# A change to a kernel

A Trainium2 kernel in raw Bass for eight cores. Each change is traced through the code before it is run; then its result is given, and at the end why.

## The inputs

From the reference program:

~~~python
D_MODEL = 2048
BATCH = 2
SEQ = 8192
DEPTH = 1
HEAD_DIM = 64
N_Q_HEADS = 16
N_KV_HEADS = 2
Q_PER_KV = N_Q_HEADS // N_KV_HEADS
ATTN_WIDTH = N_Q_HEADS * HEAD_DIM
KV_WIDTH = N_KV_HEADS * HEAD_DIM
WINDOW = 128
BLOCK = 128
ROPE_THETA = 10000.0
CONV_WIDTH = D_MODEL - ATTN_WIDTH
SHORT_CONV_K = 3
MIX_WIDTH = ATTN_WIDTH + CONV_WIDTH
IN_WIDTH = ATTN_WIDTH + 2 * KV_WIDTH + 3 * CONV_WIDTH
D_FF = 5632
FFN_CONV_K = 3
LN_EPS = 1e-5
DEEPNORM_ALPHA = (2 * DEPTH) ** 0.25
DEEPNORM_BETA = (8 * DEPTH) ** -0.25
NEG_INF = -1e30
def setup_inputs(seed: int = 0) -> dict:
    key = jax.random.key(seed)
    ks = jax.random.split(key, 12)
    f32 = jnp.float32
    x = jax.random.normal(ks[0], (BATCH, SEQ, D_MODEL), f32)
    w_in = jax.random.normal(ks[1], (DEPTH, D_MODEL, IN_WIDTH), f32) * D_MODEL ** -0.5
    attn_sinks = jax.random.normal(ks[2], (DEPTH, N_Q_HEADS), f32) * 0.5
    short_conv_w = jax.random.normal(ks[3], (DEPTH, SHORT_CONV_K, CONV_WIDTH), f32) * SHORT_CONV_K ** -0.5
    w_out = jax.random.normal(ks[4], (DEPTH, MIX_WIDTH, D_MODEL), f32) * (MIX_WIDTH ** -0.5 * DEEPNORM_BETA)
    ln1_g = 1.0 + 0.02 * jax.random.normal(ks[5], (DEPTH, D_MODEL), f32)
    ln1_b = 0.02 * jax.random.normal(ks[6], (DEPTH, D_MODEL), f32)
    ffn_w_up = jax.random.normal(ks[7], (DEPTH, D_MODEL, 2 * D_FF), f32) * D_MODEL ** -0.5
    ffn_conv_w = jax.random.normal(ks[8], (DEPTH, FFN_CONV_K, 2 * D_FF), f32) * FFN_CONV_K ** -0.5
    ffn_w_down = jax.random.normal(ks[9], (DEPTH, D_FF, D_MODEL), f32) * (D_FF ** -0.5 * DEEPNORM_BETA)
    ln2_g = 1.0 + 0.02 * jax.random.normal(ks[10], (DEPTH, D_MODEL), f32)
    ln2_b = 0.02 * jax.random.normal(ks[11], (DEPTH, D_MODEL), f32)
    return {"x": x, "w_in": w_in, "attn_sinks": attn_sinks, "short_conv_w": short_conv_w,
            "w_out": w_out, "ln1_g": ln1_g, "ln1_b": ln1_b, "ffn_w_up": ffn_w_up,
            "ffn_conv_w": ffn_conv_w, "ffn_w_down": ffn_w_down, "ln2_g": ln2_g, "ln2_b": ln2_b}
~~~

## The kernel

This version passes the check below. Parts that the changes do not touch are left out, as marked.

~~~python
import contextlib
import numpy as np
import concourse.bass as bass
import concourse.mybir as mybir
from concourse.bass_utils import run_bass_kernel_spmd
F32 = mybir.dt.float32
BF16 = mybir.dt.bfloat16
U16 = mybir.dt.uint16
ALU = mybir.AluOpType
AF = mybir.ActivationFunctionType
AXX = mybir.AxisListType.X
ALL = (0, 1, 2, 3, 4, 5, 6, 7)
CONV = (0, 1, 2, 3)
SB, PTB, OB = ((4,), (5,)), (6,), (7,)
class Cfg:
    def __init__(self):
        self.D, self.KC, self.F = 2048, 16, 5632
        self.T, self.NU, self.NB = 1024, 2, 8
        self.NW, self.ND = 256, 8
        self.FCH, self.FQ, self.CQ = 44, 4, 11
        self.BATCH, self.SEQ, self.NCORES = 2, 8192, 8
        self.alpha = 2.0 ** 0.25
def tiles(a, b, step):
    out = []
    while a < b:
        n = min(step, b - a)
        out.append((a, n))
        a += n
    return out
class Signal:
    def __init__(self, sem, name, table, step=1):
        self.s, self.name, self.table, self.step, self.n = sem, name, table, step, 0
    def up(self, key=None):
        self.n += self.step
        if key is not None:
            self.table[self.name, key] = self.n
        return self.step
    def at(self, key):
        return self.table.get((self.name, key), self.step)
class Banks:
    def __init__(self, table):
        self.table, self.n, self.uses, self.turn = table, 0, [0] * 8, {}
    def take(self, key, among):
        r = self.turn.get(among, 0)
        self.turn[among] = r + 1
        b = among[r % len(among)]
        k = self.uses[b]
        self.uses[b] += 1
        self.table["bank", key] = (b, k)
        self.table["place", key] = self.n
        self.n += 1
        return b, k
    def of(self, key):
        return self.table.get(("bank", key), (0, 0))
    def place(self, key):
        return self.table.get(("place", key), 0)
def build_program(cfg):
    table = {}
    _build(cfg, table)
    return _build(cfg, table)
def _build(cfg, table):
    c = cfg
    D, KC, T, NU, NB, NW, ND = c.D, c.KC, c.T, c.NU, c.NB, c.NW, c.ND
    FCH, FQ, CQ = c.FCH, c.FQ, c.CQ
    XW = 256 + T
    MW = 2 + T
    HS = 4096
    NHS = 8
    HALO = NB
    nc = bass.Bass("TRN2", target_bir_lowering=False)
    def din(name, shape):
        return nc.dram_tensor(name, list(shape), F32, kind="ExternalInput").ap()
# ... lines 73 to 89 left out
    out_d = nc.dram_tensor("out", [NU, T, D], F32, kind="ExternalOutput").ap()
    RX, M, H, Z, G, RING, CONST = 41024, 32832, 16384, 65536, 16384, NHS * HS, 6144
    ARENA = RX + M + H + Z + G + RING + CONST
    assert ARENA <= 207 * 1024, ARENA
    es = contextlib.ExitStack()
    with es:
        arena = es.enter_context(nc.sbuf_tensor("arena", [128, ARENA // 4], F32))
        ps = es.enter_context(nc.psum_tensor("ps", [128, 8, 512], F32))
        def view(base, dtype, shape):
            esz = 2 if dtype == BF16 else 4
            n = int(np.prod(shape)) * esz
            ap = arena[:, base // 4:(base + n + 3) // 4]
            if dtype != F32:
                ap = ap.bitcast(dtype)
            if len(shape) == 2:
                ap = ap.rearrange("p (a b) -> p a b", a=shape[0])
            elif len(shape) == 3:
                ap = ap.rearrange("p (a b c) -> p a b c", a=shape[0], b=shape[1])
            return ap
        class Alloc:
            def __init__(self, base, size):
                self.cur, self.limit = base, base + size
            def get(self, dtype, shape):
                esz = 2 if dtype == BF16 else 4
                n = (int(np.prod(shape)) * esz + 3) // 4 * 4
                v = view(self.cur, dtype, shape)
                self.cur += n
                assert self.cur <= self.limit, ("region overflow", self.cur - self.limit)
                return v
        base, cur = {}, 0
# ... lines 120 to 123 left out
        x1T = view(base["RX"], BF16, [KC, MW])
        zh = view(base["RX"] + KC * MW * 2, F32, [D])[0:2]
        mixT = view(base["M"], BF16, [KC, MW])
        cosT = view(base["M"], F32, [XW])
        sinT = view(base["M"] + XW * 4, F32, [XW])
        ma = Alloc(base["M"], M)
        ubuf = ma.get(F32, [4, MW])
        acc_a = ma.get(F32, [T])
        acc_g = ma.get(F32, [T])
        hT = [ma.get(BF16, [T]) for _ in range(4)]
        hT += [view(base["H"] + 2 * T * i, BF16, [T]) for i in range(CQ - 4)]
        krot = view(base["H"], BF16, [XW])
        v = view(base["H"] + XW * 2, BF16, [NB + 2, 128])
        swp = [view(base["H"] + 8192 + 2048 * i, F32, [512]) for i in range(2)]
        rt0 = [view(base["H"] + 12288 + 2048 * i, F32, [512]) for i in range(2)]
        xb = [view(base["H"] + 4096 * i, BF16, [D]) for i in range(2)]
        xp = view(base["H"] + 8192, F32, [NB, NW])
        z = view(base["Z"], F32, [NB, D])
        za = Alloc(base["Z"], Z)
        qrot = za.get(BF16, [8, MW])
        assert za.cur <= base["Z"] + 3 * D * 4
        za.cur = base["Z"] + 3 * D * 4
        cs = [za.get(F32, [512]) for _ in range(2)]
        chbuf = [za.get(F32, [T + 4]) for _ in range(2)]
        cacc = [za.get(F32, [MW]) for _ in range(2)]
        prob = [za.get(BF16, [512]) for _ in range(3)]
        pdp = [za.get(BF16, [2, 512]) for _ in range(2)]
        ga = Alloc(base["G"], G)
        ln_g = ga.get(F32, [D])
        ln_b = ga.get(F32, [D])
# ... lines 154 to 168 left out
        rstd = ca.get(F32, [NB + 1])
        HALF = D // 2
# ... lines 171 to 177 left out
        def ring(slot, shape):
            return view(side[slot] if slot in side else base["RING"] + slot * HS, BF16, shape)
        def signal(name, step=1):
            return Signal(es.enter_context(nc.semaphore(name)), name, table, step)
        banks = Banks(table)
        full = [es.enter_context(nc.semaphore("ps_full%d" % b)) for b in range(8)]
        free = [es.enter_context(nc.semaphore("ps_free%d" % b)) for b in range(8)]
# ... lines 185 to 188 left out
        for i, at in enumerate((KC * MW * 2, 0, CQ * NW * 2, 2 * CQ * NW * 2)):
# ... lines 190 to 201 left out
        kept = signal("kept")
        carried = signal("carried")
        tapped = signal("tapped")
        conv_step = signal("conv_step")
        attn_step = signal("attn_step")
        expd = signal("expd")
        ln_step = signal("ln_step")
        sd_ready = signal("sd_ready")
        normed = signal("normed")
        scaled = signal("scaled")
        shifted = signal("shifted")
        x1_row = signal("x1_row")
        x1_halo = signal("x1_halo")
        ffn_step = signal("ffn_step")
        silu_done = signal("silu_done")
        h_done = signal("h_done")
        KT = [[(126, 258), (384, 256), (640, 256), (896, 384)], tiles(256, XW, 512)]
        QT = [[(254, 130), (384, 256), (640, 256), (896, 384)], tiles(256, XW, 512)]
        CT = [tiles(252, XW, 343), tiles(256, XW, 512)]
        BT = [tiles(254, XW, 342), tiles(256, XW, 512)]
        VG = [[(0, 3), (3, 2), (5, 2), (7, 3)], [(2, 4), (6, 4)]]
        FT = tiles(0, MW, 342)
        ROWS = [[HALO] + list(range(NB)), list(range(NB))]
        STEPS = [[(p, i) for p in range(4) for i in range(1 if u == 0 else 2, NB + 2)] for u in range(NU)]
        def queries(i):
            return (0, 2) if i == 1 else (2 + (i - 2) * 128, 128)
        def first_order(u):
            if u == 0:
                head = []
                for t in range(4):
                    head += [("k", 0, t), ("v", 0, t)] + [("q", j, t) for j in range(t)]
                    if t < 3:
                        head += [("q", t, k) for k in range(t + 1)]
            else:
                head = [(name, j, t) for t in range(2) for name, j in (("k", 0), ("v", 0), ("q", 0), ("q", 1))]
            return head + [("q", j, t) for j in range(2 if u else 3, 8) for t in range(len(QT[u]))]
        def conv_order(u):
# ... lines 239 to 254 left out
                s += 1
            return order
        def row_tail(rows, behind):
            order = [(n, r) for n in range(4) for r in rows]
            order += [(n, r) for r in rows[:2] for n in range(4, ND - 1)] + [(ND - 1, r) for r in rows[:2]]
            order += [(n, r) for r in rows[2:len(rows) - behind] for n in range(4, ND)]
            return order + [(n, r) for n in range(4, ND) for r in rows[len(rows) - behind:] if behind]
        def out_order(u):
            rows = ROWS[u]
            order = [("wo", n, r) for n, r in row_tail(rows, 2)]
            after = {}
            for k, r in enumerate(rows):
                after["wo", ND - 1, r] = [("scale", 0, r)]
                if k < len(rows) - 2:
                    after["wo", ND - 1, r] = ([("T", 0, rows[k - 2])] * (k > 1) + [("scale", 0, r)]
                                              + [("cast", 0, rows[k - 1])] * (k > 0))
            after["wo", 4, rows[-1]] = [("T", 0, rows[-4])]
            after["wo", 6, rows[-1]] = [("cast", 0, rows[-3])]
            return [x for item in order for x in [item] + after.get(item, [])]
        def up_order(u):
            order = [("up", 0, 0), ("T", 0, NB - 3), ("cast", 0, NB - 2), ("up", 1, 0), ("up", 0, 1), ("cast", 0, NB - 1),
                     ("up", 1, 1), ("T", 0, NB - 2), ("T", 0, NB - 1), ("up", 0, 2), ("up", 1, 2)]
            return order + [("up", ch, t) for ch in range(2, CQ) for t in range(len(FT))]
        def down_order(u, q):
            if q < FQ - 1:
                return [(n, r) for n in range(ND) for r in range(NB)]
            if u + 1 < NU:
                return row_tail(list(range(NB)), 2)
            order = [(0, r) for r in range(NB)] + [(n, r) for r in range(2) for n in range(1, 4)]
            order += [(n, r) for r in range(2) for n in range(4, ND)]
            return order + [(n, r) for r in range(2, NB) for n in range(1, ND)]
        def rows_of(t):
            t0, n = FT[t]
            return [r for r in range(NB) if 2 + r * 128 < t0 + n and 2 + (r + 1) * 128 > t0]
        def mix_rows(r):
            return (0, 2, 1) if r == HALO else (2 + 128 * r, 128, r + 2)
        def zrow(r):
            return zh if r == HALO else z[:, r, :]
        wplan, wlast, wseq = {}, {}, []
        pos = [0]
        def place(key, src, shape, halves, last_group):
            if halves == 2 and pos[0] % 2:
                pos[0] += 1
            slot = pos[0] % NHS
            pos[0] += halves
            wplan[key] = (slot, shape)
            wseq.append((key, src, [wlast[slot + i] for i in range(halves) if slot + i in wlast]))
            for i in range(halves):
                wlast[slot + i] = last_group
# ... lines 304 to 327 left out
        def landed(eng, key):
            b, k = banks.of(key)
            eng.wait_ge(full[b], k + 1)
            return b
        def taken(eng, key):
            b, k = banks.of(key)
            eng.wait_ge(free[b], k + 1)
        block = es.enter_context(nc.Block())
        @block.tensor
        def _(pe):
            def begin(key, among=ALL):
                b, k = banks.take(key, among)
                if k:
                    pe.wait_ge(free[b], k)
                return b
            def weights(key):
                slot, shape = wplan[key]
                pe.wait_ge(w_in_slot[slot].s, w_in_slot[slot].at(key))
                return ring(slot, shape)
            def chunk(b, w, src, t0, n):
                for kc in range(KC):
                    ins = pe.matmul(ps[:, b, 0:n], w[:, kc, :], src[:, kc, t0:t0 + n], start=(kc == 0), stop=(kc == KC - 1))
                ins.then_inc(full[b], 1)
            def scores(u, s):
                p, i = STEPS[u][s]
                q0, nq = queries(i)
                bs = [begin((u, "S", s, kv), SB[kv]) for kv in range(2)]
                for cj in range(2):
                    for kv in range(2):
# ... lines 357 to 362 left out
                        if cj == 1:
                            ins.then_inc(full[bs[kv]], 1)
            def turned(u, s):
                p, i = STEPS[u][s]
                nq = queries(i)[1]
                b = begin((u, "PT", s), PTB)
                pe.wait_ge(attn_step.s, attn_step.at((u, s, "prob")))
                pT = ps[:, b, :].bitcast(BF16)
                for g in range(4):
                    ins = pe.transpose(pT[:, g * nq:(g + 1) * nq], prob[s % 3][0:nq, g * 128:(g + 1) * 128], ident[0:nq, 0:nq])
                ins.then_inc(full[b], 1)
            def weighted(u, s):
                p, i = STEPS[u][s]
                nq = queries(i)[1]
                b = begin((u, "O", s), OB)
                taken(pe, (u, "PT", s))
                for kv in range(2):
                    p0 = 64 * kv
                    prev = vc[:, p0:p0 + 64] if u and i == 2 else v[:, i - 1, p0:p0 + 64]
                    pe.matmul(ps[p0:p0 + 64, b, 0:2 * nq], v[:, i, p0:p0 + 64], pdp[s % 2][:, 0, 2 * nq * kv:2 * nq * (kv + 1)],
                              start=True, stop=False)
                    ins = pe.matmul(ps[p0:p0 + 64, b, 0:2 * nq], prev, pdp[s % 2][:, 1, 2 * nq * kv:2 * nq * (kv + 1)],
                                    start=False, stop=True)
                ins.then_inc(full[b], 1)
            def row_turned(u, r):
                nr = 2 if r == HALO else 128
                pe.wait_ge(x1_row.s, x1_row.at((u, r)))
                for k in range(2):
                    b = begin((u, "x1T", r, k))
                    pT = ps[:, b, :].bitcast(BF16)
                    for j in range(8):
                        kc = 8 * k + j
                        ins = pe.transpose(pT[:, j * nr:(j + 1) * nr], xb[ROWS[u].index(r) % 2][0:nr, kc * 128:(kc + 1) * 128],
                                           ident[0:nr, 0:nr])
                    ins.then_inc(full[b], 1)
            def up(u, ch, t):
                t0, n = FT[t]
                if ch < 2:
                    if u:
                        pe.wait_ge(x1_halo.s, 1)
                    for r in rows_of(t) + ([] if u else [HALO]):
                        for k in range(2):
                            taken(pe, (u, "x1T", r, k))
                for h in range(2):
                    chunk(begin((u, "up", ch, t, h)), weights((u, "up", ch, h)), x1T, t0, n)
            for u in range(NU):
                for kind, j, t in first_order(u):
                    if kind == "k":
                        for i in range(4):
                            pe.wait_ge(x_in[t][i].s, x_in[t][i].at(u))
                        chunk(begin((u, "k", t)), weights((u, "k")), xT, KT[u][t][0], KT[u][t][1])
                    elif kind == "q":
                        chunk(begin((u, "q", j, t)), weights((u, "q", j)), xT, QT[u][t][0], QT[u][t][1])
                    else:
                        w = weights((u, "v"))
                        if u == 0 and t == 0:
                            pe.wait_ge(set_up.s, set_up.at("xzero"))
                        k0, nk = VG[u][t]
                        b = begin((u, "v", t))
                        for i in range(nk):
                            for kc in range(KC):
                                ins = pe.matmul(ps[:, b, i * 128:(i + 1) * 128], xT[:, kc, (k0 + i) * 128:(k0 + i + 1) * 128],
                                                w[:, kc, :], start=(kc == 0), stop=(kc == KC - 1))
                        ins.then_inc(full[b], 1)
                if u == 0:
                    for i in (4, 5, 6, 7, 8):
                        pe.wait_ge(const_in[i].s, 16)
                ns = len(STEPS[u])
                for kind, a, t in conv_order(u):
# ... lines 432 to 465 left out
                for q in range(FQ):
# ... lines 467 to 484 left out
                    for n, r in down_order(u, q)[NB:]:
                        w = weights((u, "dn", q, n))
                        b = begin((u, "dn", q, n, r))
                        for cq in range(CQ):
                            ins = pe.matmul(ps[:, b, 0:NW], hT[cq][:, r * 128:(r + 1) * 128], w[:, cq, :], start=(cq == 0),
                                            stop=(cq == CQ - 1))
                        ins.then_inc(full[b], 1)
        @block.scalar
        def _(act):
            rope_no = [0]
            def swap(u, name, n):
                k = rope_no[0]
                rope_no[0] += 1
                if k >= 2:
                    act.wait_ge(rot.s, k - 1)
                b = landed(act, (u,) + name)
                for d0, s0 in ((0, 32), (32, 0), (64, 96), (96, 64)):
                    ins = act.activation(out=swp[k % 2][d0:d0 + 32, 0:n], in_=ps[s0:s0 + 32, b, 0:n], func=AF.Copy)
                ins.then_inc(swapped.s, swapped.up((u,) + name))
            def exps(u, s):
                p, i = STEPS[u][s]
# ... lines 506 to 509 left out
                for g in range(4):
# ... lines 511 to 513 left out
                    if cj == 1:
                        ins.then_inc(free[b], 1)
                act.activation(out=aesc[sl][0:nq, :], in_=asc[sl][0:nq, :], func=AF.Exp).then_inc(expd.s, expd.up((u, s)))
            def attn_out(u, s):
                p, i = STEPS[u][s]
                q0, nq = queries(i)
                b = landed(act, (u, "O", s))
                act.activation(out=mixT[:, 2 * p:2 * p + 2, q0:q0 + nq], in_=ps[:, b, 0:2 * nq].rearrange("p (a b) -> p a b", a=2),
                               func=AF.Copy).then_inc(free[b], 1)
            def root(u, key, r):
                nr = 2 if r == HALO else 128
                act.wait_ge(ln_step.s, ln_step.at((key, r, "mv")))
                act.activation(out=rstd[0:nr, r:r + 1], in_=mv[0:nr, r, 1:2], func=AF.Sqrt, bias=eps[0:nr, :]).then_inc(
                    sd_ready.s, sd_ready.up((key, r)))
            def scale(u, key, r):
                nr = 2 if r == HALO else 128
                act.wait_ge(ln_step.s, ln_step.at((key, r, "rs")))
                act.wait_ge(scaled.s, scaled.at((key, r)))
                act.activation(out=zrow(r), in_=zrow(r), func=AF.Copy, scale=rstd[0:nr, r:r + 1]).then_inc(
                    normed.s, normed.up((key, r)))
            def row_cast(u, r):
                k = ROWS[u].index(r)
                nr = 2 if r == HALO else 128
                if k >= 2:
                    landed(act, (u, "x1T", ROWS[u][k - 2], 1))
                act.wait_ge(shifted.s, shifted.at(((u, 1), r)))
                act.activation(out=xb[k % 2][0:nr, :], in_=zrow(r), func=AF.Copy).then_inc(x1_row.s, x1_row.up((u, r)))
            def row_back(u, r):
                for k in range(2):
                    b = landed(act, (u, "x1T", r, k))
                    pT = ps[:, b, :].bitcast(BF16)
                    if r == HALO:
                        ins = act.activation(out=x1T[:, 8 * k:8 * k + 8, 0:2], in_=pT[:, 0:16].rearrange("p (a b) -> p a b", a=8),
                                             func=AF.Copy, scale=flag)
                    else:
                        ins = act.activation(out=x1T[:, 8 * k:8 * k + 8, 2 + 128 * r:130 + 128 * r],
                                             in_=pT[:, 0:1024].rearrange("p (a b) -> p a b", a=8), func=AF.Copy)
                    ins.then_inc(free[b], 1)
            def up(u, ch, t):
                t0, n = FT[t]
                if t == 0 and ch >= 2:
                    act.wait_ge(h_done.s, h_done.at((u, ch - 2)))
                for h in range(2):
                    b = landed(act, (u, "up", ch, t, h))
                    act.activation(out=ubuf[:, 2 * (ch % 2) + h, t0:t0 + n], in_=ps[:, b, 0:n], func=AF.Copy).then_inc(free[b], 1)
                if t == len(FT) - 1:
                    act.wait_ge(ffn_step.s, ffn_step.at((u, ch, 0, 0)))
                    act.activation(out=acc_a, in_=acc_a, func=AF.Silu).then_inc(silu_done.s, silu_done.up((u, ch)))
            act.wait_ge(const_in[3].s, 16)
            act.wait_ge(set_up.s, set_up.at("eps"))
            for u in range(NU):
                for kind, j, t in first_order(u):
# ... lines 566 to 569 left out
                    else:
                        k0, nk = VG[u][t]
                        b = landed(act, (u, "v", t))
                        act.activation(out=v[:, k0:k0 + nk, :], in_=ps[:, b, 0:nk * 128].rearrange("p (a b) -> p a b", a=nk),
                                       func=AF.Copy).then_inc(free[b], 1)
                if u:
                    for i in range(NB):
                        act.wait_ge(out_sent[i].s, out_sent[i].at(u - 1))
                ns = len(STEPS[u])
                for kind, a, t in conv_order(u):
# ... lines 580 to 584 left out
                    elif kind == "C":
                        k = a * len(CT[u]) + t
                        if u and t == 0:
                            if a >= 2:
                                act.wait_ge(conv_step.s, conv_step.at((u, a - 2, 0)))
                            act.activation(out=chbuf[a % 2][:, 2:4], in_=convc[:, a, :], func=AF.Copy).then_inc(
                                carried.s, carried.up((u, a)))
                        if k >= 2:
                            taken(act, (u, "H", (k - 2) // len(CT[u]), (k - 2) % len(CT[u])))
                        b = landed(act, (u, "C", a, t))
                        n = CT[u][t][1]
                        act.activation(out=cs[k % 2][:, 0:n], in_=ps[:, b, 0:n], func=AF.Copy).then_inc(free[b], 1)
                    elif kind == "H" and t == len(CT[u]) - 1:
                        taken(act, (u, "H", a, t))
                        if u:
                            act.wait_ge(carried.s, carried.at((u, a)))
                        else:
                            act.activation(out=convc[:, a, :], in_=chbuf[a % 2][:, T + 2:T + 4], func=AF.Copy).then_inc(
                                kept.s, kept.up(("conv", a)))
                        if a >= 2:
                            taken(act, (u, "B", a - 2, len(BT[u]) - 1))
                        c0 = 2 if u else 0
                        act.activation(out=cacc[a % 2][:, c0:MW], in_=chbuf[a % 2][:, c0 + 2:MW + 2], func=AF.Copy,
                                       scale=scw[:, 3 * a + 2:3 * a + 3]).then_inc(tapped.s, tapped.up((u, a)))
                if u == 0:
                    act.activation(out=kc_, in_=krot[:, (NB + 1) * 128:(NB + 2) * 128], func=AF.Copy)
                    act.activation(out=vc, in_=v[:, NB + 1, :], func=AF.Copy).then_inc(kept.s, kept.up("kv"))
                if u:
                    landed(act, (u, "wo", 0, 0))
                    act.wait_ge(kept.s, kept.at("x1"))
                    act.activation(out=x1T[:, :, 0:2], in_=x1c, func=AF.Copy).then_inc(x1_halo.s, x1_halo.up(u))
                for kind, n, r in out_order(u):
                    if kind == "wo" and n == ND - 1:
                        root(u, (u, 1), r)
                    elif kind == "scale":
                        scale(u, (u, 1), r)
                    elif kind == "cast":
                        row_cast(u, r)
                    elif kind == "T":
                        row_back(u, r)
                for kind, ch, t in up_order(u):
                    if kind == "up":
                        up(u, ch, t)
                    elif kind == "cast":
                        row_cast(u, t)
                    else:
                        row_back(u, t)
                        if u == 0 and t == NB - 1:
                            for k in range(2):
                                taken(act, (u, "x1T", t, k))
                            act.activation(out=x1c, in_=x1T[:, :, T:T + 2], func=AF.Copy).then_inc(kept.s, kept.up("x1"))
                for q in range(1, FQ):
                    for ch in range(q * CQ, (q + 1) * CQ):
                        for t in range(len(FT)):
                            up(u, ch, t)
                for n, r in down_order(u, FQ - 1):
                    if n == ND - 1:
# ... lines 642 to 645 left out
        def _(dve):
            rope_no = [0]
            def rope(u, name, t0, n):
                k = rope_no[0]
                rope_no[0] += 1
                key = (u,) + name
                if k >= 2:
                    dve.wait_ge(rot.s, k - 1)
                dve.wait_ge(swapped.s, swapped.at(key))
                b = banks.of(key)[0]
                dve.tensor_tensor(out=rt0[k % 2][:, 0:n], in0=ps[:, b, 0:n], in1=cosT[:, t0:t0 + n], op=ALU.mult).then_inc(free[b], 1)
                dve.tensor_tensor(out=swp[k % 2][:, 0:n], in0=swp[k % 2][:, 0:n], in1=sinT[:, t0:t0 + n], op=ALU.mult).then_inc(
                    rope_step.s, rope_step.up(key))
            def merged(u, s):
# ... lines 660 to 680 left out
            def probabilities(u, s):
# ... lines 682 to 690 left out
                for g in range(4):
                    pg = prob[s % 3][0:nq, g * 128:(g + 1) * 128]
                    ins = dve.tensor_scalar(out=pg, in0=pg, scalar1=arden[sl][0:nq, g:g + 1], scalar2=None, op0=ALU.mult)
                ins.then_inc(attn_step.s, attn_step.up((u, s, "prob")))
            def split(u, s):
                p, i = STEPS[u][s]
                nq = queries(i)[1]
                b = landed(dve, (u, "PT", s))
                pT = ps[:, b, :].bitcast(BF16)[:, 0:4 * nq].rearrange("p (a b) -> p a b", a=4)
                for k, m in ((0, mTd), (1, mTp)):
                    ins = dve.tensor_tensor(out=pdp[s % 2][:, k, 0:4 * nq].rearrange("p (a b) -> p a b", a=4), in0=pT,
                                            in1=m[:, 128 - nq:128].unsqueeze(1).broadcast_to([128, 4, nq]), op=ALU.mult)
                ins.then_inc(free[b], 1)
            def moments(u, key, r):
                nr = 2 if r == HALO else 128
                dve.wait_ge(ln_step.s, ln_step.at((key, r, "bn", ND - 1)))
                dve.bn_aggr(out=mv[0:nr, r, :], in_=st[0:nr, r, :, :].rearrange("p a b -> p (a b)")).then_inc(
                    ln_step.s, ln_step.up((key, r, "mv")))
            def gain(u, key, r):
                nr = 2 if r == HALO else 128
                dve.wait_ge(ln_step.s, ln_step.at((key, r, "mv")))
                dve.scalar_tensor_tensor(out=zrow(r), in0=zrow(r), scalar=mv[0:nr, r, 0:1], in1=ln_g[0:nr, :], op0=ALU.subtract,
                                         op1=ALU.mult).then_inc(scaled.s, scaled.up((key, r)))
                dve.wait_ge(sd_ready.s, sd_ready.at((key, r)))
                dve.reciprocal(out=rstd[0:nr, r:r + 1], in_=rstd[0:nr, r:r + 1]).then_inc(ln_step.s, ln_step.up((key, r, "rs")))
            def last_row(key, r):
                parts = [z[:, r, h * HALF:(h + 1) * HALF] for h in range(2)]
                dve.wait_ge(ln_step.s, ln_step.at((key, r, "mv")))
                for h in range(2):
                    dve.scalar_tensor_tensor(out=parts[h], in0=parts[h], scalar=mv[:, r, 0:1], in1=ln_g[:, h * HALF:(h + 1) * HALF],
                                             op0=ALU.subtract, op1=ALU.mult).then_inc(scaled.s, scaled.up((key, r, h)))
                dve.wait_ge(sd_ready.s, sd_ready.at((key, r)))
                dve.reciprocal(out=rstd[:, r:r + 1], in_=rstd[:, r:r + 1]).then_inc(ln_step.s, ln_step.up((key, r, "rs")))
                dve.wait_ge(ln_step.s, ln_step.at((key, r, "rs")))
                for h in range(2):
                    dve.wait_ge(scaled.s, scaled.at((key, r, h)))
                    dve.scalar_tensor_tensor(out=parts[h], in0=parts[h], scalar=rstd[:, r:r + 1], in1=ln_b[:, h * HALF:(h + 1) * HALF],
                                             op0=ALU.mult, op1=ALU.add).then_inc(finished.s, finished.up(h))
            def statistics(u, key, r, n, group):
                nr = 2 if r == HALO else 128
                taken(dve, group)
                dve.bn_stats(out=st[0:nr, r, n, :], in_=zrow(r)[:, n * NW:(n + 1) * NW]).then_inc(
                    ln_step.s, ln_step.up((key, r, "bn", n)))
            dve.memset(eps, 1e-5).then_inc(set_up.s, set_up.up("eps"))
            dve.memset(krot[:, 0:126], 0.0)
            dve.memset(xT[:, :, 0:126], 0.0).then_inc(set_up.s, set_up.up("xzero"))
            for u in range(NU):
                for i in range(2):
                    dve.wait_ge(tab_in[i].s, tab_in[i].at(u))
                for kind, j, t in first_order(u):
                    if kind == "k":
# ... lines 742 to 744 left out
                if u == 0:
                    for i in (0, 1, 2, 3, 5):
                        dve.wait_ge(const_in[i].s, 16)
                    dve.tensor_scalar(out=nsink, in0=sinkp, scalar1=-1.0, scalar2=None, op0=ALU.mult).then_inc(set_up.s, set_up.up("nsink"))
                    dve.tensor_scalar(out=negb, in0=flag, scalar1=-1.0, scalar2=1e30, op0=ALU.add, op1=ALU.mult).then_inc(
                        set_up.s, set_up.up("negb"))
                    dve.wait_ge(set_up.s, set_up.at("negb"))
                    dve.tensor_scalar(out=maskF, in0=sel, scalar1=negb, scalar2=None, op0=ALU.mult).then_inc(set_up.s, set_up.up("maskF"))
                dve.wait_ge(set_up.s, set_up.at("maskF"))
                ns = len(STEPS[u])
                for kind, a, t in conv_order(u):
# ... lines 756 to 762 left out
                    elif kind == "H":
# ... lines 764 to 772 left out
                        if t == len(CT[u]) - 1:
                            c0 = 2 if u else 0
                            dve.wait_ge(tapped.s, tapped.at((u, a)))
                            dve.scalar_tensor_tensor(out=ca[:, c0:MW], in0=cb[:, c0 + 1:MW + 1], scalar=scw[:, 3 * a + 1:3 * a + 2],
                                                     in1=ca[:, c0:MW], op0=ALU.mult, op1=ALU.add).then_inc(
                                conv_step.s, conv_step.up((u, a, 1)))
                            dve.wait_ge(conv_step.s, conv_step.at((u, a, 1)))
                            dve.scalar_tensor_tensor(out=ca[:, c0:MW], in0=cb[:, c0:MW], scalar=scw[:, 3 * a:3 * a + 1],
                                                     in1=ca[:, c0:MW], op0=ALU.mult, op1=ALU.add).then_inc(
                                conv_step.s, conv_step.up((u, a, 0)))
                    elif kind == "B":
# ... lines 784 to 787 left out
                        dve.tensor_tensor(out=mixT[:, 8 + a, t0 - 254:t0 - 254 + n], in0=ps[:, b, 0:n],
                                          in1=cacc[a % 2][:, t0 - 254:t0 - 254 + n], op=ALU.mult).then_inc(free[b], 1)
                dve.wait_ge(xp_in.s, xp_in.at(u))
                if u == 0:
# ... lines 792 to 795 left out
                for kind, n, r in out_order(u):
                    if kind != "wo":
                        continue
                    nr = 2 if r == HALO else 128
                    if n and r != HALO:
                        dve.wait_ge(z_in[n].s, z_in[n].at(u))
                    b = landed(dve, (u, "wo", n, r))
                    zs = zrow(r)[:, n * NW:(n + 1) * NW]
                    src = xp[:, r, :] if n == 0 and r != HALO else zs
                    dve.scalar_tensor_tensor(out=zs, in0=src, scalar=c.alpha, in1=ps[0:nr, b, 0:NW], op0=ALU.mult,
                                             op1=ALU.add).then_inc(free[b], 1)
                    statistics(u, key, r, n, (u, "wo", n, r))
                    if n == ND - 1:
                        moments(u, key, r)
                        gain(u, key, r)
                for q in range(FQ):
                    for cq in range(CQ):
                        ch = q * CQ + cq
                        if ch:
                            dve.wait_ge(h_done.s, h_done.at((u, ch - 1)))
                        for h, acc in ((0, acc_a), (1, acc_g)):
                            w0, w1, w2 = (fcw[:, 6 * ch + 3 * h + k:6 * ch + 3 * h + k + 1] for k in range(3))
                            ub = ubuf[:, 2 * (ch % 2) + h, :]
                            for t in range(len(FT)):
                                taken(dve, (u, "up", ch, t, h))
                            dve.tensor_scalar(out=acc, in0=ub[:, 2:2 + T], scalar1=w2, scalar2=None, op0=ALU.mult).then_inc(
                                ffn_step.s, ffn_step.up((u, ch, h, 2)))
                            dve.wait_ge(ffn_step.s, ffn_step.at((u, ch, h, 2)))
                            dve.scalar_tensor_tensor(out=acc, in0=ub[:, 1:1 + T], scalar=w1, in1=acc, op0=ALU.mult,
                                                     op1=ALU.add).then_inc(ffn_step.s, ffn_step.up((u, ch, h, 1)))
                            dve.wait_ge(ffn_step.s, ffn_step.at((u, ch, h, 1)))
                            dve.scalar_tensor_tensor(out=acc, in0=ub[:, 0:T], scalar=w0, in1=acc, op0=ALU.mult,
                                                     op1=ALU.add).then_inc(ffn_step.s, ffn_step.up((u, ch, h, 0)))
                        if q:
                            landed(dve, (u, "dn", q - 1, ND - 1, NB - 1))
                        dve.wait_ge(silu_done.s, silu_done.at((u, ch)))
                        dve.wait_ge(ffn_step.s, ffn_step.at((u, ch, 1, 0)))
                        dve.tensor_tensor(out=hT[cq], in0=acc_a, in1=acc_g, op=ALU.mult).then_inc(h_done.s, h_done.up((u, ch)))
                    if q == FQ - 1:
                        for i in range(2):
                            dve.wait_ge(lnp_in[i].s, lnp_in[i].at((u, 2)))
                    key = (u, 2)
                    for n, r in down_order(u, q):
                        b = landed(dve, (u, "dn", q, n, r))
                        zs = z[:, r, n * NW:(n + 1) * NW]
                        if q == 0:
                            dve.scalar_tensor_tensor(out=zs, in0=zs, scalar=c.alpha, in1=ps[:, b, 0:NW],
                                                     op0=ALU.mult, op1=ALU.add).then_inc(free[b], 1)
                        else:
                            taken(dve, (u, "dn", q - 1, n, r))
                            dve.tensor_tensor(out=zs, in0=zs, in1=ps[:, b, 0:NW], op=ALU.add).then_inc(free[b], 1)
                        if q == FQ - 1:
                            statistics(u, key, r, n, (u, "dn", q, n, r))
                            if n == ND - 1:
# ... lines 850 to 855 left out
        def _(pool):
# ... lines 857 to 859 left out
            def load_x(u, t, i):
                t0, n = KT[u][t]
                s0 = t0 - (256 if u else 126)
                src = (x1_d if u else x0_d)[:, 4 * i:4 * i + 4, s0:s0 + n]
                pool.dma_start(out=xT[:, 4 * i:4 * i + 4, t0:t0 + n], in_=src).then_inc(x_in[t][i].s, x_in[t][i].up(u))
            def load_next():
                key, src, before = wseq[seq[0]]
                seq[0] += 1
                slot, shape = wplan[key]
                for last_group in before:
                    landed(pool, last_group)
                pool.dma_start(out=ring(slot, shape), in_=src).then_inc(w_in_slot[slot].s, w_in_slot[slot].up(key))
            def feed(group):
                while seq[0] < len(wseq) and max([0] + [banks.place(k) for k in wseq[seq[0]][2]]) <= banks.place(group):
                    load_next()
            def rope_sum(u, name, dst, n):
                k = rope_no[0]
                rope_no[0] += 1
                key = (u,) + name
                feed(key)
                pool.wait_ge(rope_step.s, rope_step.at(key))
                taken(pool, key)
                pool.tensor_tensor(out=dst, in0=rt0[k % 2][:, 0:n], in1=swp[k % 2][:, 0:n], op=ALU.add).then_inc(rot.s, rot.up(key))
            def shift(u, key, r, group):
                nr = 2 if r == HALO else 128
                feed(group)
                pool.wait_ge(normed.s, normed.at((key, r)))
                pool.tensor_tensor(out=zrow(r), in0=zrow(r), in1=ln_b[0:nr, :], op=ALU.add).then_inc(shifted.s, shifted.up((key, r)))
            for t, weights_first in enumerate((1, 2, 1, 1)):
                for _ in range(weights_first):
# ... lines 890 to 896 left out
            for u in range(NU):
                if u:
                    for i in range(3):
                        pool.wait_ge(out_sent[i].s, out_sent[i].at(u - 1))
                for kind, j, t in first_order(u):
                    if kind == "k":
                        t0, n = KT[u][t]
                        rope_sum(u, ("k", t), krot[:, t0:t0 + n], n)
                    elif kind == "q":
                        t0, n = QT[u][t]
                        rope_sum(u, ("q", j, t), qrot[:, j, t0 - 254:t0 - 254 + n], n)
                for i in range(2):
                    pool.wait_ge(lnp_in[i].s, lnp_in[i].at((u, 1)))
                for kind, n, r in out_order(u):
                    if kind == "wo" and n == ND - 1:
                        shift(u, (u, 1), r, (u, "wo", 5, NB - 1) if r == NB - 3 else (u, "wo", n, r))
                feed((u, "up", FCH - 1, len(FT) - 1, 1))
                if u + 1 < NU:
                    landed(pool, (u, "up", FCH - 1, len(FT) - 1, 1))
                    for k2 in range(KC // 2):
                        if 2 <= k2 < 6:
                            feed((u, "dn", FQ - 1, k2 - 2, NB - 1))
                        load_x(u + 1, k2 // 4, k2 % 4)
                for i in range(2):
                    pool.wait_ge(lnp_in[i].s, lnp_in[i].at((u, 2)))
                for n, r in down_order(u, FQ - 1):
                    if n == ND - 1 and (u + 1 < NU or r < NB - 1):
                        shift(u, (u, 2), r, (u, "dn", FQ - 1, 5, NB - 1) if r == NB - 3 and u + 1 < NU else (u, "dn", FQ - 1, n, r))
        @block.sync
        def _(sp):
            for u in range(NU):
# ... lines 928 to 938 left out
                if u:
                    for r in range(NB):
                        sp.wait_ge(shifted.s, shifted.at(((u - 1, 2), r)))
                        sp.dma_start(out=out_d[u - 1, r * 128:(r + 1) * 128, :], in_=z[:, r, :]).then_inc(
                            out_sent[r].s, out_sent[r].up(u - 1))
                sp.dma_start(out=ln_g, in_=ln_d[0]).then_inc(lnp_in[0].s, lnp_in[0].up((u, 1)))
                sp.dma_start(out=ln_b, in_=ln_d[1]).then_inc(lnp_in[1].s, lnp_in[1].up((u, 1)))
                x_rows = xtm_d[u].rearrange("(r p) d -> p r d", p=128)
                sp.wait_ge(rot.s, rot.at((u, "q", 7, len(QT[u]) - 1)))
# ... lines 948 to 970 left out
def _win_cols():
    i = np.arange(64)
    cols = [1024 + np.arange(128), 1152 + np.arange(128)]
    for j in range(8):
        cols.append(np.concatenate([j * 64 + i, (j + 8) * 64 + i]))
    for cc in range(8):
        for base in (2304, 3328, 1280):
            cols.append(base + cc * 128 + np.arange(128))
    return cols
def make_in_maps(cfg, x, w_in, attn_sinks, short_conv_w, w_out, ln1_g, ln1_b, ffn_w_up, ffn_conv_w, ffn_w_down,
                 ln2_g, ln2_b):
    c = cfg
    D, KC, T, NU = c.D, c.KC, c.T, c.NU
# ... lines 984 to 1012 left out
    for core in range(c.NCORES):
# ... lines 1014 to 1020 left out
        for u in range(NU):
# ... lines 1022 to 1024 left out
            cosT[u] = np.tile(cs_, (4, 1))
# ... lines 1026 to 1035 left out
def run(cfg, **inputs):
    nc = build_program(cfg)
    in_maps = make_in_maps(cfg, **inputs)
    res = run_bass_kernel_spmd(nc, in_maps, core_ids=list(range(cfg.NCORES)))
    c = cfg
    cps = c.NCORES // c.BATCH
    out = np.zeros((c.BATCH, c.SEQ, c.D), np.float32)
    for core in range(c.NCORES):
        b, r = core // cps, core % cps
        o = np.asarray(res.results[core]["out"]).reshape(c.NU * c.T, c.D)
        out[b, r * c.NU * c.T:(r + 1) * c.NU * c.T] = o
    return out
def kernel(x, w_in, attn_sinks, short_conv_w, w_out, ln1_g, ln1_b, ffn_w_up, ffn_conv_w, ffn_w_down, ln2_g, ln2_b):
    cfg = Cfg()
    return run(cfg, x=x, w_in=w_in, attn_sinks=attn_sinks, short_conv_w=short_conv_w, w_out=w_out, ln1_g=ln1_g,
               ln1_b=ln1_b, ffn_w_up=ffn_w_up, ffn_conv_w=ffn_conv_w, ffn_w_down=ffn_w_down, ln2_g=ln2_g, ln2_b=ln2_b)
~~~

## The check

Each version is built for the chip and then run in the instruction-level simulator with its race detector on. The run must end, and the outputs must be finite and agree with the reference within bounds. A version can fail by a data race, a semaphore race, a deadlock, NaN or inf, wrong values, a read of memory that it has not written, or a refusal by the build. The simulator fills memory that was never written with NaN and refuses most reads of bytes that still belong to an earlier tile.

## Change 1, to the kernel above

~~~diff
--- before.py
+++ after.py
@@ -136,7 +136,7 @@
         v = view(base["H"] + XW * 2, BF16, [NB + 2, 128])
         swp = [view(base["H"] + 8192 + 2048 * i, F32, [512]) for i in range(2)]
         rt0 = [view(base["H"] + 12288 + 2048 * i, F32, [512]) for i in range(2)]
-        xb = [view(base["H"] + 4096 * i, BF16, [D]) for i in range(2)]
+        xb = [view(base["H"] + 4096 * i, BF16, [D]) for i in range(4)]
         xp = view(base["H"] + 8192, F32, [NB, NW])
         z = view(base["Z"], F32, [NB, D])
         za = Alloc(base["Z"], Z)
@@ -211,6 +211,7 @@
         scaled = signal("scaled")
         shifted = signal("shifted")
         x1_row = signal("x1_row")
+        x1_late = signal("x1_late")
         x1_halo = signal("x1_halo")
         ffn_step = signal("ffn_step")
         silu_done = signal("silu_done")
@@ -222,6 +223,7 @@
         VG = [[(0, 3), (3, 2), (5, 2), (7, 3)], [(2, 4), (6, 4)]]
         FT = tiles(0, MW, 342)
         ROWS = [[HALO] + list(range(NB)), list(range(NB))]
+        LATE = (NB - 2, NB - 1)
         STEPS = [[(p, i) for p in range(4) for i in range(1 if u == 0 else 2, NB + 2)] for u in range(NU)]
         def queries(i):
             return (0, 2) if i == 1 else (2 + (i - 2) * 128, 128)
@@ -264,16 +266,15 @@
             order = [("wo", n, r) for n, r in row_tail(rows, 2)]
             after = {}
             for k, r in enumerate(rows):
-                after["wo", ND - 1, r] = [("scale", 0, r)]
                 if k < len(rows) - 2:
-                    after["wo", ND - 1, r] = ([("T", 0, rows[k - 2])] * (k > 1) + [("scale", 0, r)]
+                    after["wo", ND - 1, r] = ([("T", 0, rows[k - 3])] * (k > 2) + [("scale", 0, r)]
                                               + [("cast", 0, rows[k - 1])] * (k > 0))
-            after["wo", 4, rows[-1]] = [("T", 0, rows[-4])]
-            after["wo", 6, rows[-1]] = [("cast", 0, rows[-3])]
+            after["wo", 4, rows[-1]] = [("T", 0, rows[-5])]
+            after["wo", 6, rows[-1]] = [("cast", 0, rows[-3]), ("T", 0, rows[-4])]
             return [x for item in order for x in [item] + after.get(item, [])]
         def up_order(u):
-            order = [("up", 0, 0), ("T", 0, NB - 3), ("cast", 0, NB - 2), ("up", 1, 0), ("up", 0, 1), ("cast", 0, NB - 1),
-                     ("up", 1, 1), ("T", 0, NB - 2), ("T", 0, NB - 1), ("up", 0, 2), ("up", 1, 2)]
+            order = [("up", 0, 0), ("T", 0, NB - 3), ("up", 1, 0), ("T", 0, NB - 2), ("up", 0, 1), ("scale", 0, NB - 2),
+                     ("T", 0, NB - 1), ("up", 1, 1), ("scale", 0, NB - 1), ("up", 0, 2), ("up", 1, 2)]
             return order + [("up", ch, t) for ch in range(2, CQ) for t in range(len(FT))]
         def down_order(u, q):
             if q < FQ - 1:
@@ -386,13 +387,16 @@
                 ins.then_inc(full[b], 1)
             def row_turned(u, r):
                 nr = 2 if r == HALO else 128
-                pe.wait_ge(x1_row.s, x1_row.at((u, r)))
+                if r in LATE:
+                    pe.wait_ge(x1_late.s, x1_late.at((u, r)))
+                else:
+                    pe.wait_ge(x1_row.s, x1_row.at((u, r)))
                 for k in range(2):
                     b = begin((u, "x1T", r, k))
                     pT = ps[:, b, :].bitcast(BF16)
                     for j in range(8):
                         kc = 8 * k + j
-                        ins = pe.transpose(pT[:, j * nr:(j + 1) * nr], xb[ROWS[u].index(r) % 2][0:nr, kc * 128:(kc + 1) * 128],
+                        ins = pe.transpose(pT[:, j * nr:(j + 1) * nr], xb[ROWS[u].index(r) % 4][0:nr, kc * 128:(kc + 1) * 128],
                                            ident[0:nr, 0:nr])
                     ins.then_inc(full[b], 1)
             def up(u, ch, t):
@@ -527,17 +531,22 @@
                     sd_ready.s, sd_ready.up((key, r)))
             def scale(u, key, r):
                 nr = 2 if r == HALO else 128
-                act.wait_ge(ln_step.s, ln_step.at((key, r, "rs")))
-                act.wait_ge(scaled.s, scaled.at((key, r)))
+                if key[1] == 1 and r in LATE:
+                    act.wait_ge(x1_late.s, x1_late.at((u, r)))
+                else:
+                    act.wait_ge(ln_step.s, ln_step.at((key, r, "rs")))
+                    act.wait_ge(scaled.s, scaled.at((key, r)))
                 act.activation(out=zrow(r), in_=zrow(r), func=AF.Copy, scale=rstd[0:nr, r:r + 1]).then_inc(
                     normed.s, normed.up((key, r)))
             def row_cast(u, r):
                 k = ROWS[u].index(r)
                 nr = 2 if r == HALO else 128
-                if k >= 2:
-                    landed(act, (u, "x1T", ROWS[u][k - 2], 1))
+                if k >= 4:
+                    landed(act, (u, "x1T", ROWS[u][k - 4], 1))
+                elif k >= 2:
+                    taken(act, (u, "wo", 0, NB - 1))
                 act.wait_ge(shifted.s, shifted.at(((u, 1), r)))
-                act.activation(out=xb[k % 2][0:nr, :], in_=zrow(r), func=AF.Copy).then_inc(x1_row.s, x1_row.up((u, r)))
+                act.activation(out=xb[k % 4][0:nr, :], in_=zrow(r), func=AF.Copy).then_inc(x1_row.s, x1_row.up((u, r)))
             def row_back(u, r):
                 for k in range(2):
                     b = landed(act, (u, "x1T", r, k))
@@ -625,8 +634,8 @@
                 for kind, ch, t in up_order(u):
                     if kind == "up":
                         up(u, ch, t)
-                    elif kind == "cast":
-                        row_cast(u, t)
+                    elif kind == "scale":
+                        scale(u, (u, 1), t)
                     else:
                         row_back(u, t)
                         if u == 0 and t == NB - 1:
@@ -726,6 +735,13 @@
                     dve.wait_ge(scaled.s, scaled.at((key, r, h)))
                     dve.scalar_tensor_tensor(out=parts[h], in0=parts[h], scalar=rstd[:, r:r + 1], in1=ln_b[:, h * HALF:(h + 1) * HALF],
                                              op0=ALU.mult, op1=ALU.add).then_inc(finished.s, finished.up(h))
+            def late_row(u, key, r):
+                k = ROWS[u].index(r)
+                landed(dve, (u, "x1T", ROWS[u][k - 4], 1))
+                dve.wait_ge(ln_step.s, ln_step.at((key, r, "rs")))
+                dve.wait_ge(scaled.s, scaled.at((key, r)))
+                dve.scalar_tensor_tensor(out=xb[k % 4], in0=zrow(r), scalar=rstd[:, r:r + 1], in1=ln_b, op0=ALU.mult,
+                                         op1=ALU.add).then_inc(x1_late.s, x1_late.up((u, r)))
             def statistics(u, key, r, n, group):
                 nr = 2 if r == HALO else 128
                 taken(dve, group)
@@ -808,6 +824,8 @@
                     if n == ND - 1:
                         moments(u, key, r)
                         gain(u, key, r)
+                        if r in LATE:
+                            late_row(u, key, r)
                 for q in range(FQ):
                     for cq in range(CQ):
                         ch = q * CQ + cq
@@ -909,7 +927,10 @@
                     pool.wait_ge(lnp_in[i].s, lnp_in[i].at((u, 1)))
                 for kind, n, r in out_order(u):
                     if kind == "wo" and n == ND - 1:
-                        shift(u, (u, 1), r, (u, "wo", 5, NB - 1) if r == NB - 3 else (u, "wo", n, r))
+                        if r == NB - 3:
+                            shift(u, (u, 1), r, (u, "wo", 5, NB - 1))
+                        else:
+                            shift(u, (u, 1), r, (u, "wo", ND - 1, NB - 1) if r in LATE else (u, "wo", n, r))
                 feed((u, "up", FCH - 1, len(FT) - 1, 1))
                 if u + 1 < NU:
                     landed(pool, (u, "up", FCH - 1, len(FT) - 1, 1))
~~~

### Trace

1. The diff, hunk by hunk.
- `xb` grows from two to four 4096-byte buffers in region H.
- A semaphore `x1_late` and `LATE = (6, 7)` are added.
- `out_order`: T entries go one row later, and the last two rows lose their "scale".
- `up_order`: the casts of rows 6 and 7 become scales, and the T entries move.
- `row_turned` waits on `x1_late` for late rows and indexes `xb` modulo 4.
- `scale` waits on `x1_late` for late rows under key `(u,1)`.
- `row_cast` uses modulo 4, with `landed` at k-4 or `taken` of `(u,"wo",0,7)`.
- ACT's `up_order` loop dispatches "scale" in place of "cast".
- `late_row` is new on DVE: z, `rstd` and `ln_b` into `xb`. It is called after `gain`.
- The Pool shifts of rows 6 and 7 both feed up to `(u,"wo",7,7)`.

2. Do the larger buffers fit, and whose bytes do they take? `xb[0..3]` spans H+0 to H+16384, exactly the size of H. `xp` is 8*256*4 = 8192 bytes at H+8192, so `xb[2]` and `xb[3]` lie on it. Its readers are the n=0 groups. `row_tail` puts n=0 of every row first, row 7 last, and a cast at k=2 or 3 executes `taken(act, (u, "wo", 0, NB - 1))`, which DVE raises after its last `xp` read. The later users of those buffers wait for transposes that follow k=2 and 3. `swp` and `rt0` share the bytes, but the sync queue waits for the last `rot` before the lines that load rows. hT[4..10] covers H+0 to H+14336. hT[4] is written after `silu_done` of channel 4, and ACT reaches that only after every `row_back`, which waits for the transposes.

3. Is each row transposed once, after its buffer is filled? For u=0, rows = [8,0..7]. T of rows[0..3] comes at k=3..6, rows[4] after `("wo",4,7)`, rows[5] after `("wo",6,7)`, and rows 5, 6, 7 in `up_order`. Casts cover rows[0..5] at k=1..6 and rows[6] after `("wo",6,7)`. For u=1, T of rows[0..2] comes at k=3..5, then rows[3], rows[4], and again 5, 6, 7. Complete. PE's dispatch of these entries is left out.

4. Buffer reuse. At u=0, row 6 has k=7, `xb[3]`, and `late_row` waits for T of rows[3]; row 7 has k=8, `xb[0]`, and waits for T of rows[4]. At u=1, k=6 and 7 use `xb[2]` and `xb[3]` and wait for rows[2] and rows[3]. `landed` of half 1 means all transposes of that row are done, since the Trainium skill says matmuls complete in program order. `row_cast` at k=4, 5, 6 waits likewise on rows[0], [1], [2]. `x1_late` counts 1, 2 for u=0 and 3, 4 for u=1, from DVE alone, so no other engine's increment can meet a wait.

5. Can the new order hang? DVE's `gain(6)` needs ACT's `root(6)`, which ACT reaches after `cast` of row 5 and T of rows[-4]. The cast needs Pool's shift of row 5, whose feed stops at `("wo",5,7)`. PE gets there with only T of rows[-5], cast earlier. Then Pool feeds to `("wo",7,7)` and waits for `normed` of row 6. ACT issues that scale after up(0,0), T5, up(1,0), T6, up(0,1). Four wo weights at 8192 bytes occupy eight slots, and the up weights at 4096 bytes can fill those eight for channels 0 to 3 once wo 4..7 end, so channels 0 and 1 need nothing behind the stalled shift. The exact `place` calls that fill `wlast` are left out; no cycle shows.

6. Do the up tiles have their columns? `FT` is (0,342), (342,342), (684,342). Tile 0 needs rows 0..2, tile 1 rows 2..5, tile 2 rows 5..7. T5 comes before up(0,1), and T7 before up(0,2). `taken` guards each.

7. Is `late_row` itself ordered and legal? It waits for `rs` and `scaled` of its row, so `rstd` and z are complete. Operands are SBUF tensors from partition 0, fp32 in and bf16 out. `ln_b` is already in use here: Pool's shift for the earlier rows waits for its load. DVE's own wait on `lnp_in` lies in left-out lines, but `late_row` waits transitively through row casts (T of rows[3] or [4] follows `shifted`). Its value, (z-mean)*g*rstd+b, is what the cast held. ACT's `scale` overwrites z only after `x1_late`, so that write does not overtake the read.

8. Which waits left with the two casts? The removed `row_cast` of rows 6 and 7 carried `act.wait_ge(shifted.s, shifted.at(((u, 1), r)))`. Through `x1_row`, PE transposes, up, `hT` and the down groups, that wait put Pool's addition to z before DVE's residual update. Now PE starts rows 6 and 7 from `x1_late`, which precedes both the scale and the shift. What now orders Pool's in-place `pool.tensor_tensor(out=zrow(r), ...)` on rows 6 and 7 before the q=0 line `dve.scalar_tensor_tensor(out=zs, in0=zs, scalar=c.alpha, ...)`?

9. Candidates. That DVE line waits only `landed(dve, (u, "dn", 0, n, r))`. In the printed lines `shifted` under key `(u,1)` is waited on only by `row_cast`, never for rows 6 and 7. DVE waits for `lnp_in` at `(u,2)` only when `q == FQ - 1`, so even a sync wait hidden in the left-out lines could protect only that later pass. What remains is Pool's program order: after shift(7) it issues the DMAs of later up weights, and PE waits for those DMAs.

10. Does that program order suffice? The Trainium skill states for GpSimd that completion gates what waits on the semaphore and does not hold back the next Pool instruction; cores may run ahead while others still write. A weight DMA's semaphore counts its own data, not the addition's. So Pool's write is not formally completed before DVE's access to the same bytes. The kernel's own style agrees that engine order is not counted: DVE waits on its own `h_done` before reusing `acc`. ACT's `normed` is awaited by Pool alone.

11. How large is the hazard in time? Channels 4 to 10 run between, so the values would most likely be right. The accesses remain unordered by any semaphore: z[:, 6] and z[:, 7], 2048 fp32 each, written by Pool and read and written by DVE.

12. Weighing. Reuse of `xb`, coverage, tiles and the feed close. The lost order between the late shift and the first down pass is present for both u, on every schedule, as a missing edge. A detector that works by semaphore edges should report it before any wrong value could show. The doubt is whether it credits Pool's queue order ahead of the weight DMAs. The forecast is a data race on z rows 6 and 7.

Verdict before the run: it fails with a data race (chance of passing: 27 in 100).

### Result

The version failed with a data race.

~~~text
RaceCondition: Single-core race (core 0)
READ(arena) without proper synchronization with prior op WRITE(arena) which is Pool instruction #119, but this READ is only synchronized with Pool instructions through #114.
Prior Instruction I-33376 :  PL TensorTensor out=[dt.float32@arena_set+34848:[[52768, 128], [1, 2048]]] in=[dt.float32@arena_set+34848:[[52768, 128], [1, 2048]], dt.float32@arena_set+40992:[[52768, 128], [1, 2048]]] op=AluOpType.add  update:S[shifted]++1
Current Instruction I-28522 : DVE TensorScalarPtr out=[dt.float32@arena_set+34848:[[52768, 128], [1, 256]]] in=[dt.float32@arena_set+34848:[[52768, 128], [1, 256]], 1.189207115002721, dt.float32@ps_set+1024:[[4096, 128], [1, 256]]] op0=AluOpType.mult reverse0=False op1=AluOpType.add reverse1=False apply_transpose=False is_tensor_scalar_addr=False is_scalar_tensor_tensor=True is_tensor_tensor_scan=False negate_second_output=False  update:S[ps_free2]++1
~~~

## Trying a fix

Steps 8 to 10 found it: arena element 34848 is z row 6. Pool #119, the `shifted` addition, is unordered before DVE's alpha update, which is synchronized only through #114. The repair must make DVE await `shifted` for rows 6 and 7 before their first residual update.

~~~diff
--- before.py
+++ after.py
@@ -858,4 +858,6 @@
                         zs = z[:, r, n * NW:(n + 1) * NW]
                         if q == 0:
+                            if n == 0 and r in LATE:
+                                dve.wait_ge(shifted.s, shifted.at(((u, 1), r)))
                             dve.scalar_tensor_tensor(out=zs, in0=zs, scalar=c.alpha, in1=ps[:, b, 0:NW],
                                                      op0=ALU.mult, op1=ALU.add).then_inc(free[b], 1)
~~~

The first down pass meets rows 6 and 7 first at n == 0, so one wait per row orders all later DVE accesses, and through `normed` ACT's scale too. Only Pool raises `shifted`. The shifts need `x1_late` and ACT's scales, both before this pass, so no cycle appears. The remaining risk is a second fault behind the reported one, such as a left-out wait tied to the removed casts. Chance of passing: 88 in 100.

The patched version passed the check.

The run confirms that the missing edge was the fault and that no second one lay behind it in the simulator; the patched version was not run on a chip. The patch cures the fault: DVE waits for each late row's own addition, and the change stays whole. The additions may still run beside the first down pass until DVE reaches row 6 or 7 at `n == 0`. A wait by ACT on `shifted` before channel 10's `Silu` should give the same order, through `silu_done`, but it was not run.

## Why change 1 failed

The deciding rule: a Pool instruction's completion gates what waits on its semaphore and does not hold back the next Pool instruction. The Trainium skill's GPSIMD page states it, and the message applies it. Before the change, the late rows' casts waited on `shifted`, and everything up to the down groups followed from them. On a chip much work lies between, and whether values would suffer is not settled (not run).

The trace in hindsight. The forecast was right, and by the real cause. Step 8 decided it: it listed the `shifted` wait that left with the two casts; steps 9 and 10 showed that nothing printed replaced it.

One slip, in step 7: "T of rows[3] or [4] follows `shifted`" holds for u = 0 only. For u = 1, k - 4 gives rows[2] and rows[3]; the conclusion stands.

The result settles the doubt in step 12: Pool's queue order ahead of the weight DMAs was not credited. The message names row 6 alone; row 7 is likely the same, and the patch waits for each. The space, column and counter numbers recount correctly. Step 5 rested in part on the left-out `place` calls and the PE dispatch; the patched version, with the same order of work, ended.

To carry over. When a change lets consumers start from an earlier product, list what else the removed wait ordered, here an in-place Pool addition that a later DVE pass over `z` still needed. A later DMA issued from the same Pool queue does not stand in for a wait on that addition's semaphore.
